# A change to a kernel

A Trainium2 kernel in raw Bass. Each change is traced through the code before it is run; then its result is given, and at the end why.

## The inputs

From the reference program:

~~~python
D_MODEL = 1024
BATCH = 1
SEQ = 256
DEPTH = 2
N_EVEN = (DEPTH + 1) // 2
N_ODD = DEPTH // 2
D_PLE = 256
D_FF = 4 * D_MODEL
DN_ALPHA = (2.0 * DEPTH) ** 0.25
DN_BETA = (8.0 * DEPTH) ** -0.25
LN_EPS = 1e-5
NEG = -1e30
A_HEADS = 4
A_DH = D_MODEL // 8
A_W = A_HEADS * A_DH
A_CONV = 4
A_CHUNK = 64
B_HEADS = 8
B_DH = 64
B_W = B_HEADS * B_DH
B_KV = 2
B_HPG = B_HEADS // B_KV
B_KVW = B_KV * B_DH
B_CMP_LEN = 32
B_CMP_STRIDE = 16
B_CMP_HID = 128
B_SEL_BLK = 64
B_SEL_N = 16
B_WIN = 512
B_QBLK = 64
C_HEADS = 8
C_DN = 128
C_DR = 64
C_DV = 128
C_QL = 512
C_KVL = 256
C_IDX_HEADS = 8
C_IDX_DH = 64
C_IDX_DR = 32
C_TOPK = 256
C_QBLK = 128
ROPE_BASE = 10000.0
EVEN_SIZES = (A_W, A_W, A_W, A_W, A_HEADS, A_HEADS, B_W, B_KVW, B_KVW, B_KVW, B_KVW, B_KVW, B_KVW, 3 * B_HEADS)
ODD_SIZES = (C_QL, C_KVL, C_DR, C_IDX_DH, C_IDX_HEADS)
N_MIXERS = 4
GROUP_W = D_MODEL // N_MIXERS
HEAD_DIM = 64
N_HEADS = GROUP_W // HEAD_DIM
D_FF_2 = 2816
FFN_RESID = 0.5
SC_WIDTH = 3
def setup_inputs(seed=0):
    out = dict(first_inputs(seed))
    for name, value in second_inputs(seed + 1).items():
        if name != "x":
            out[name + "_2"] = value
    return out
def setup_inputs(seed=0):
    import zlib
    import numpy as np
    out = dict(_drawn_inputs(seed))
    spreads = {}
    factors = {'e_a_i_b': 8.0,
     'e_a_norm': 7.669,
     'e_b_cmp_pos': 5.885,
     'e_b_g_b': 8.0,
     'o_q_norm': 6.538,
     'o_kv_norm': 8.0,
     'o_ik_g': 6.574,
     'o_ik_b': 7.288}
    for name, (base, spread) in spreads.items():
        noise = np.random.default_rng([zlib.crc32(name.encode()), seed]).standard_normal(out[name].shape)
        drawn = base * np.exp(spread * noise) if base else spread * noise
        out[name] = __import__('jax').numpy.asarray(drawn.astype(out[name].dtype))
    for name, factor in factors.items():
        out[name] = (out[name] * factor).astype(out[name].dtype)
    return out
~~~

## The kernel

This version passes the check below. Parts that the changes do not touch are left out, as marked.

~~~python
from contextlib import ExitStack
import numpy as np
from concourse import mybir
F32 = mybir.dt.float32
I32 = mybir.dt.int32
ALU = mybir.AluOpType
ACT = mybir.ActivationFunctionType
AX_X = mybir.AxisListType.X
P = 128
T = 256
D = 1024
KD = D // P
LAYERS = 2
HEAD = 64
RING = 12
UNIT = 1024
# ... lines 17 to 30 left out
SCW, CMW = 3, 31
RMS_EPS, LN_EPS = 1e-6, 1e-5
# ... lines 33 to 38 left out
ALPHA = (2.0 * LAYERS) ** 0.25
# ... lines 40 to 57 left out
LEAD, TAIL, HELD = 4, 4, 4
# ... lines 59 to 62 left out
LN1, LN2, PLE = range(3)
def columns(table):
    at, out = 0, {}
# ... lines 66 to 70 left out
COL2, NCOL2 = columns(VEC2)
# ... lines 72 to 77 left out
        self.sem, self.labels, self.marked = sem, labels, 0
# ... lines 79 to 82 left out
    def at(self, label, layer=0):
# ... lines 84 to 94 left out
class Core:
    def __init__(self, nc, ctx):
# ... lines 97 to 102 left out
        self.tmp = self.tiles("tmp", KD)
        self.cat = self.tiles("cat", KD)
        self.spare = self.sb("spare", 1)
        self.std = self.tiles("std", 2)
# ... lines 107 to 109 left out
        self.psum = ctx.enter_context(nc.psum_tensor("psum", [P, 8, 512], F32))
# ... lines 111 to 113 left out
        self.freed = self.sem("ring_units_freed")
        self.proj_ready = self.sem("proj_ready")
# ... lines 116 to 119 left out
        self.hid_ready = self.sem("hidden_ready")
        self.job_done = self.sem("strassen_products")
        self.tokens_summed = self.sem("strassen_sums_of_tokens")
        self.dve_summed = self.sem("strassen_sums_by_vector")
        self.pool_summed = self.sem("strassen_sums_by_pool")
        self.hid_summed = self.sem("strassen_sums_of_hidden")
        self.joined = self.sem("strassen_joined")
        self.first_copied = self.sem("strassen_first_copied")
        self.part_copied = self.sem("down_part_copied")
        self.silu_ready = self.sem("pair_gates")
        self.part_done = self.sem("down_parts")
        self.parts_free = self.sem("down_parts_joined")
        self.saved = self.sem("output_saved")
# ... lines 133 to 138 stand in the diff
        flat = lambda x: x.rearrange("p n t -> p (n t)")
# ... lines 140 to 143 left out
        self.shared, self.upper, self.lower = flat(self.hid), flat(self.hid_act), flat(self.rstd)
        self.copied = flat(self.std)
    def sb(self, name, width, dtype=F32):
        return self.ctx.enter_context(self.nc.sbuf_tensor(name, [P, width], dtype))[:, :]
    def tiles(self, name, n, width=T):
        return self.sb(name, n * width).rearrange("p (n t) -> p n t", n=n)
    def sem(self, name):
        return self.ctx.enter_context(self.nc.semaphore(name))
    def bank(self, i, width=T):
        return self.psum[:, i, :].rearrange("p (n t) -> p n t", t=width)
# ... lines 154 to 156 left out
    def eps(self, value):
        a = COLC["eps"][0] + EPS[value]
        return self.const[:, a:a + 1]
class Arena:
    def __init__(self, ap):
        self.ap, self.at, self.top = ap, 0, 0
    def sb(self, width):
        self.at += width
        self.top = max(self.top, self.at)
        assert self.at <= self.ap.shape[1], (self.at, self.ap.shape[1])
        return self.ap[:, self.at - width:self.at]
    def tiles(self, n, width=T):
        return self.sb(n * width).rearrange("p (n t) -> p n t", n=n)
# ... lines 170 to 173 left out
    last = None
    for i in range(KD):
        last = pe.matmul(out, unit[:, i, :], rhs[:, i, :], start=(i == 0), stop=(i == KD - 1),
                         skip_group_check=True)
# ... lines 178 to 183 left out
def pe_take(k, pe, w, split=None):
    slot = w.n["unit"] % RING
    pe.wait_ge(k.filled[slot], w.filled())
    w.n["unit"] += 1
    unit = k.ring[:, slot, :]
    return unit if split is None else unit.rearrange("p (k c) -> p k c", c=split)
def pe_hand_back(k, w, ins, units=None):
    units = w.owed if units is None else units
# ... lines 192 to 194 left out
def half(tt):
    return slice(tt * P, tt * P + P)
def border(block, layer, which):
    return (block * LAYERS + layer) * 3 + which
def pe_turn_h(k, pe, n, tt, src):
    for b in range(2):
        pe.wait_ge(k.h_scaled, (2 * n + tt) * 2 + b + 1)
        for j in range(4):
            last = pe.transpose(k.bank(2 * tt + b, P)[:, j, :], src[:, tt, b * 512 + j * P:b * 512 + j * P + P],
                                k.c("ident"))
        last.then_inc(k.h_turned, 1)
# ... lines 206 to 215 stand in the diff
                                skip_group_check=True)
                if not units and i == 0:
                    pe_hand_back(k, w, ins)
            units.append(unit)
    pe_normed(k, pe, n, 0)
    first(early)
    pe_turn_h(k, pe, n, 1, src)
    first(len(outs))
    pe_normed(k, pe, n, 1)
    w.owed += len(outs)
    for j, (out, unit) in enumerate(zip(outs, units)):
        for i in range(KD):
            last = pe.matmul(out[:, half(1)], unit[:, i, :], k.h[:, i, half(1)], start=(i == 0), stop=(i == KD - 1),
                             skip_group_check=True)
            if j and i == 0:
                pe_hand_back(k, w, last, 1)
        done(j, last)
def pe_rows(k, pe, w, units, lhs, tt, first, last):
    for j, unit in enumerate(units):
        for b in range(2):
            ins = pe.matmul(k.psum[:, 2 * tt + b, :], lhs(j)[:, half(tt)], unit[:, b * 512:b * 512 + 512],
# ... lines 237 to 243 left out
    units = [pe_take(k, pe, w) for _ in range(KD)]
# ... lines 245 to 250 left out
        last = pe.matmul(k.psum[:, 2 + b, :], lhs(KD - 1)[:, half(1)], units[-1][:, b * 512:b * 512 + 512],
                         start=False, stop=True, skip_group_check=True)
# ... lines 253 to 255 left out
class Ffn:
    def __init__(self, n):
        before = [self.shape(i) for i in range(n)]
        self.gated, self.tiles, self.ins, self.pairs, self.jobs, self.downs = self.shape(n)
        self.n, self.units = n, FFN_UNITS[n]
        self.lead0 = LEAD * n
        self.hid0 = sum(x[1] for x in before)
        self.job0 = sum(x[4] + x[5] for x in before)
        self.dve0 = sum(x[4] // 2 + x[5] for x in before)
        self.pool0 = sum(x[4] // 2 for x in before)
        self.down0 = sum(x[5] for x in before)
        self.pair0 = sum(x[3] for x in before)
        self.silu0 = sum(x[3] for x in before if x[0])
    @staticmethod
    def shape(n):
        gated = n >= 2
        tiles, ins = FF2 if gated else FF1, 1 + gated
        pairs = (tiles - LEAD) // 2
        return gated, tiles, ins, pairs, pairs * ins, tiles // 2
    def summed(self, k, i):
        if i >= self.jobs:
            return k.dve_summed, self.dve0 + self.jobs // 2 + i - self.jobs + 1
        return (k.pool_summed, self.pool0 + i // 2 + 1) if i % 2 else (k.dve_summed, self.dve0 + i // 2 + 1)
    def joined(self, i):
        return self.pair0 + i // self.ins + 1
# ... lines 281 to 298 left out
def down_sums(k, b, eng, fn, p, done):
    i = fn.jobs + p
    s = b.sums[:, i % HELD, :, :]
    eng.wait_ge(k.job_done, fn.job0 + i - HELD + 1)
    b11, b12, b21, b22 = unit_halves(k, eng, fn, i)
    eng.tensor_tensor(s[:, 0, :], b12, b11, ALU.subtract)
    eng.tensor_tensor(s[:, 2, :], b22, b12, ALU.subtract)
    eng.drain()
# ... lines 307 to 319 stand in the diff
        return last
    pe.wait_ge(k.tokens_summed, fn.n + 1)
    hs = k.h_sums
    for i in range(fn.jobs):
        a, c = pe_take(k, pe, w, P), pe_take(k, pe, w, P)
        if i == 2:
            pe.wait_ge(k.hid_ready, fn.hid0 + LEAD)
# ... lines 327 to 329 left out
        first = pe.matmul(out[:, 0, :], a[:, 0, :], k.h[:, 0, low], start=True, stop=False, skip_group_check=True)
# ... lines 331 to 340 left out
    units = {}
    def take(p):
        pe.wait_ge(*fn.summed(k, fn.jobs + p))
        pe.wait_ge(k.hid_summed, fn.down0 + p + 1)
        units[p] = pe_take(k, pe, w), pe_take(k, pe, w)
    def part(name, p):
        (a, c), s, x = units[p], b.sums[:, (fn.jobs + p) % HELD, :, :], k.x_sums[:, p % HELD, :, :]
        f1, f2 = b.hid_all[:, 2 * p, :], b.hid_all[:, 2 * p + 1, :]
        bank, lhs, rhs = {
            1: (4, f1[:, low], a[:, 0:512]), 2: (0, f2[:, low], c[:, 0:512]), 3: (1, x[:, 3, :], c[:, 512:1024]),
            4: (2, f2[:, high], s[:, 3, :]), 5: (6, x[:, 0, :], s[:, 0, :]), 6: (5, x[:, 1, :], s[:, 1, :]),
            7: (3, x[:, 2, :], s[:, 2, :])}[name]
        return pe.matmul(k.psum[:, bank, :], lhs, rhs, start=(p == 0), stop=(p == fn.downs - 1), skip_group_check=True)
# ... lines 354 to 364 left out
    for p in range(2, fn.downs - TAIL):
        take(p)
        part(1, p)
        part(2, p)
        part(3, p).then_inc(k.freed, 2)
        part(6, p)
        part(5, p)
# ... lines 372 to 411 stand in the diff
        if q >= 2:
            act.wait_ge(k.joined, fn.pair0 + q - 1)
        act.activation(b.pre[q % 2][:, :, 7, :], k.regions[:, i % 4:i % 4 + fn.ins, 0, :], ACT.Copy).then_inc(
            k.first_copied, 1)
        if not fn.gated:
            continue
        act.wait_ge(k.joined, fn.pair0 + q + 1)
        if q >= 1:
            act.wait_ge(k.hid_ready, fn.hid0 + LEAD + 2 * (q - 1))
        act.activation(k.silu[q % 2].rearrange("p (s c) -> p s c", c=P), b.pre[q % 2][:, 0, 0:4, :], ACT.Silu).then_inc(
# ... lines 422 to 428 stand in the diff
    dve.wait_ge(k.h_low, 2 * n_in + 2)
    dve.drain()
    dve.tensor_tensor(hs[:, 0, :, :], b12, b11, ALU.subtract)
    dve.tensor_tensor(hs[:, 2, :, :], b22, b12, ALU.subtract)
# ... lines 433 to 435 left out
    dve.tensor_tensor(hs[:, 3, :, :], hs[:, 1, :, :], b21, ALU.subtract).then_inc(k.tokens_summed, 1)
    in_sums(k, b, dve, fn, 0, k.dve_summed)
    for f in range(LEAD):
        dve.wait_ge(k.act_ready, fn.lead0 + f + 1)
# ... lines 440 to 447 stand in the diff
        for j in range(fn.ins):
            got, c = k.regions[:, (i + j) % 4, :, :], pre[:, j, :, :]
            dve.tensor_tensor(c[:, 0:5:4, :], bc(c[:, 7, :], 2), got[:, 1:3, :], ALU.add)
        dve.drain()
        for j in range(fn.ins):
# ... lines 453 to 461 left out
    for q in range(fn.pairs):
        pre, f = b.pre[q % 2], LEAD + 2 * q
# ... lines 464 to 469 left out
        if fn.gated:
            dve.wait_ge(k.silu_ready, fn.silu0 + q + 1)
            dve.tensor_tensor(out, k.silu[q % 2].rearrange("p (s c) -> p s c", c=P), pre[:, 1, 0:4, :],
                              ALU.mult).then_inc(k.hid_ready, 2)
        else:
            dve.drain()
            dve.scalar_tensor_tensor(out, pre[:, 0, 0:4, :], 0.0, pre[:, 0, 0:4, :], ALU.max, ALU.mult).then_inc(
                k.hid_ready, 2)
        while down < ahead - fn.jobs:
            down_sums(k, b, dve, fn, down, k.dve_summed)
# ... lines 480 to 513 stand in the diff
            pool.wait_ge(k.job_done, fn.job0 + fn.jobs + p - HELD + 1)
        pool.wait_ge(k.hid_ready, fn.hid0 + 2 * p + 2)
        f1, f2 = b.hid_all[:, 2 * p, :], b.hid_all[:, 2 * p + 1, :]
        pool.tensor_tensor(x[:, 0, :], f1[:, high], f2[:, high], ALU.add)
        pool.tensor_tensor(x[:, 2, :], f1[:, low], f1[:, high], ALU.subtract)
        pool.drain()
        pool.tensor_tensor(x[:, 1, :], x[:, 0, :], f1[:, low], ALU.subtract)
        pool.drain()
# ... lines 522 to 571 stand in the diff
    dve.drain()
# ... lines 573 to 578 stand in the diff
class Second:
    def __init__(self, k, arena):
        sb, tiles, sem = arena.sb, arena.tiles, k.sem
# ... lines 582 to 599 left out
        self.at, self.rt, self.bt, self.kt = tiles(2), tiles(2), tiles(2), tiles(2)
# ... lines 601 to 613 left out
        self.state = sb(NCHUNK * P).rearrange("p (c t i) -> p c t i", c=NCHUNK, t=2)
# ... lines 615 to 617 left out
        self.t2, self.vn = k.cat[:, 4:6, :], k.cat[:, 6:8, :]
# ... lines 619 to 625 stand in the diff
        pre = (k.tmp.rearrange("p n t -> p (n t)"), self.z[:, 4:12, :].rearrange("p n t -> p (n t)"))
# ... lines 627 to 633 stand in the diff
        tt = lambda *names: [f"{n}.{i}" for n in names for i in range(2)]
# ... lines 635 to 651 left out
    def p(self, name, i=None, n=1):
        a, b = COL2[name]
        return self.par[:, a:b] if i is None else self.par[:, a + i:a + i + n]
# ... lines 655 to 661 left out
def second_tensor(k, s, pe, w):
# ... lines 663 to 667 left out
        for half in range(2):
# ... lines 669 to 680 left out
        last.then_inc(*s.pe.mark(f"{name}.{what}"))
# ... lines 682 to 688 stand in the diff
            up = s.p("lora_up")
# ... lines 690 to 693 left out
            last.then_inc(*s.pe.mark("lora"))
# ... lines 695 to 701 stand in the diff
            pe_columns(k, pe, w, k.bank(4 + n % 4)[:, 0, :], k.h).then_inc(k.proj_ready, 1)
# ... lines 703 to 723 left out
        for i in range(2):
            for c in range(2):
                out = k.bank(3)[:, i, c * P:c * P + P]
                mm(out, k.c("headsel")[0:4, i * P:i * P + P], s.p("sg_b")[0:4, :], True, False)
                for h in (2 * i, 2 * i + 1):
                    rows, _ = head_rows(h)
# ... lines 730 to 744 left out
        def pair(left, right):
            def make(q, tt, h, out):
                rows, i = head_rows(h)
# ... lines 748 to 751 left out
        two_groups("before", [], 0, pair(s.bt, s.at))
# ... lines 753 to 787 left out
        for tt in range(2):
# ... lines 789 to 810 left out
        for tt in range(2):
# ... lines 812 to 817 left out
        for tt in range(2):
# ... lines 819 to 899 left out
def second_scalar(k, s, act, w):
# ... lines 901 to 905 left out
    def deviation(name, bank):
        act.wait_ge(*at(s.pe, f"{name}.sq"))
        act.activation(k.std[:, 0, :], k.bank(bank)[:, 0, :], ACT.Sqrt, bias=k.eps(LN_EPS),
                       scale=1.0 / T).then_inc(*s.act.mark(f"{name}.std"))
    def products(first, last):
        for t in range(first, last):
            tile, j = (0, t) if t < CMW else (1, t - CMW + OWN_TAPS)
            out = s.product[:, t % PRODUCTS, :]
            if t == 0:
                act.wait_ge(*at(s.pool, "zs0"))
                act.activation(s.zd[:, 0, :], s.zs[:, 0, 0:T], ACT.Identity, bias=s.p("cm_conv_b", 0),
                               scale=s.p("cm_conv_w", 0)).then_inc(s.product_ready, 1)
# ... lines 918 to 922 left out
            act.activation(out, s.zs[:, tile, j:j + T], ACT.Identity,
                           scale=s.p("cm_conv_w", tile * CMW + j)).then_inc(s.product_ready, 1)
# ... lines 925 to 927 left out
    flat = lambda x: x.rearrange("p n t -> p (n t)")
# ... lines 929 to 935 stand in the diff
                act.activation(proj2_out(s, n), k.bank(4 + n % 4)[:, 0, :], ACT.Copy).then_inc(k.even_out, 1)
        def sigmoid_out(n, out):
            act.wait_ge(k.proj_ready, w.value("proj", n + 1))
# ... lines 939 to 955 left out
        act.activation(s.e, s.run, ACT.Exp, scale=-DECAY)
        act.activation(s.e_inv, s.run, ACT.Exp, scale=DECAY)
        act.activation(s.e_before, s.run_before, ACT.Exp, scale=-DECAY).then_inc(*s.act.mark("decays"))
# ... lines 959 to 1004 left out
        for tt in range(2):
            act.wait_ge(*at(s.dve, f"on_stats.{tt}"))
            act.activation(s.on_std[tt], s.on_stats[tt][:, :, 1], ACT.Sqrt, bias=k.eps(GN_EPS)).then_inc(
                *s.act.mark(f"on_std.{tt}"))
        act_boundary(k, s, act, 3 * l + 1, "ffn2_pre_g", False)
# ... lines 1010 to 1016 stand in the diff
    def centre(name, src, bank):
        dve.wait_ge(*at(s.pe, f"{name}.sum"))
        dve.scalar_tensor_tensor(s.vc, bc(k.bank(bank)[:, 0, :], 2), -1.0 / T, src, ALU.mult, ALU.add).then_inc(
            *s.dve.mark(f"{name}.xc"))
    def scaled(name, gain, bias):
        dve.wait_ge(*at(s.act, f"{name}.std"))
# ... lines 1023 to 1073 left out
        now, before = s.pc_raw[:, :, 1:T + 1], s.pc_raw[:, :, 0:T]
# ... lines 1075 to 1163 left out
        for tt in range(2):
# ... lines 1165 to 1173 left out
        for tt in range(2):
# ... lines 1175 to 1227 left out
def second_pool(k, s, pool, w, params, gains):
# ... lines 1229 to 1239 left out
    def load_gain(n):
        pool.dma_start(s.gain, gains[n:n + 1, :].broadcast_to([P, D])).then_inc(s.gain_loaded, 16)
    pool.wait_ge(s.padded, 1)
    for l in range(LAYERS):
# ... lines 1244 to 1250 stand in the diff
        pool.tensor_tensor(s.zs[:, 0, CMW - 1:], s.z[:, 0, :], s.sz[:, 0, :], ALU.mult).then_inc(*s.pool.mark("zs0"))
# ... lines 1252 to 1274 left out
        pool.wait_ge(s.x_new, 2 * (3 * l + 2) + 2)
        load_gain(3 * l + 2)
        if l < LAYERS - 1:
# ... lines 1278 to 1284 stand in the diff
        a = arena
        self.par = a.sb(NCOL1)
        self.embed = self.p("embed").rearrange("p (n t) -> p n t", t=T)
        self.pos_i, self.pos = a.sb(T), a.sb(T)
# ... lines 1289 to 1301 left out
        self.cum, self.rows = a.sb(T), a.sb(T)
# ... lines 1303 to 1320 left out
        a.at = both
# ... lines 1322 to 1335 left out
        self.sel = a.sb(3 * P)
        self.o_lat = a.sb(8 * T).rearrange("p (h c t) -> p h c t", h=8, c=2)
        a.at = max(a.at, a.top)
        self.prob = [a.sb(512) for _ in range(3)]
# ... lines 1340 to 1349 stand in the diff
        self.ln_stats_ready, self.ln_std_ready = sem("ln_stats"), sem("ln_std")
        self.rows_loaded, self.residual = [sem(f"ln{i + 1}_rows_loaded") for i in range(2)], sem("ln_residual")
# ... lines 1352 to 1378 left out
    def p(self, name, i=None, n=1):
        a, b = COL1[name]
        return self.par[:, a:b] if i is None else self.par[:, a + i:a + i + n]
# ... lines 1382 to 1393 left out
        for i, (part, rhs) in enumerate(products):
# ... lines 1395 to 1408 left out
    src = k.bank(tile_bank(t))[:, 0, :]
# ... lines 1410 to 1423 left out
        self.k, self.f, self.before, self.branches, self.scale = k, f, before, branches, scale
# ... lines 1425 to 1434 left out
    def p(self, u, tt):
        n = self.keys(tt)
        return self.f.prob[u % 3][:, 0:self.branches * n].rearrange("p (b n) -> p b n", n=n)
# ... lines 1438 to 1474 left out
    def dve_prob(self, dve, u, tt, gate=None):
# ... lines 1476 to 1510 left out
    for tt in range(2):
# ... lines 1512 to 1550 left out
    for c, src in enumerate((f.gi, f.gt)):
        for tt in range(2):
# ... lines 1553 to 1603 left out
        for tt in range(2):
# ... lines 1605 to 1611 left out
        for tt in range(2):
# ... lines 1613 to 1628 left out
        for tt in range(2):
# ... lines 1630 to 1750 left out
    act.activation(f.num_std, f.num_var, ACT.Sqrt, bias=k.eps(LN_EPS)).then_inc(*f.act.mark("head_std"))
# ... lines 1752 to 1762 left out
        last = act.activation(f.hs[:, h, :], k.bank(5 if h < 2 else 2)[:, h % 2, :], ACT.Identity,
                              scale=f.p("a_norm", h))
    last.then_inc(*f.act.mark("heads"))
    act.wait_ge(*f.dve.at("cmp_max"))
    act.activation(f.pc, f.pc, ACT.Exp, scale=B_SCALE).then_inc(*f.act.mark("cmp_exp"))
# ... lines 1768 to 1824 left out
    dve.tensor_tensor(f.gt[r4, :], f.cum[r4, :], f.gl[r4, :], ALU.add).then_inc(*f.dve.mark("rows"))
    dve.wait_ge(*f.pe.at("v"))
    for tt in range(2):
        last = dve.tensor_copy(f.v[:, tt, :, 0:P], k.bank(tt, P))
# ... lines 1829 to 1840 left out
        for tt in range(2):
            dve.bn_stats(f.num_parts[:, h, tt, :], f.num[:, h, tt, 0:P])
        dve.drain()
        for tt in range(2):
# ... lines 1845 to 1892 left out
        for tt in range(2):
# ... lines 1894 to 1970 left out
    for tt in range(2):
# ... lines 1972 to 1988 left out
    pe_lead(k, pe, w, [pe_next_tile(k, pe, w) for _ in range(4)], border(0, 0, PLE), 2, k.x_tok,
            lambda n, last: last.then_inc(k.proj_ready, 1))
# ... lines 1991 to 1993 left out
    for tt in range(2):
# ... lines 1995 to 2003 left out
    for tt in range(2):
# ... lines 2005 to 2007 left out
        last = mm(k.bank(1)[:, 0, :], k.c("ones"), k.sq[:, 4 + i, :], i == 0, i == 1)
# ... lines 2009 to 2019 left out
        rows, i = head_rows(h)
# ... lines 2021 to 2043 left out
    for tt in range(2):
# ... lines 2045 to 2065 left out
        rows, i = head_rows(h)
# ... lines 2067 to 2126 left out
        last = row(i, 1)
# ... lines 2128 to 2133 left out
        src = k.bank(4 + t % 4)[:, 0, :]
        act.activation(k.sq[:, t, :], src, ACT.Square)
        act.activation(odd_tile_out(f, t), src, ACT.Identity, scale=f.p("q_norm", t) if t < 4 else 1.0).then_inc(
            k.even_out, 1)
# ... lines 2138 to 2159 left out
        last = act.activation(k.tmp[:, i:i + n, :], swapped[:, i:i + n, :], ACT.Copy)
# ... lines 2161 to 2191 left out
        last = dve.tensor_tensor(k.sq[:, t, :], out, out, ALU.mult)
# ... lines 2193 to 2206 left out
    for tt in range(2):
# ... lines 2208 to 2217 left out
        last = dve.scalar_tensor_tensor(f.ckvn[:, i, :], f.ckv[:, i, :], f.p("kv_norm", i), k.rstd[:, 0, :],
                                        ALU.mult, ALU.mult)
# ... lines 2220 to 2233 left out
        for tt, cols in enumerate((slice(0, P), slice(P, 3 * P))):
# ... lines 2235 to 2246 left out
    src = f.isc
    for r in range(TOPK // 8):
        dst = f.work[r % 2]
        for tt, cols in enumerate((slice(0, P), slice(P, 3 * P))):
            dve.max(f.top[:, tt, :], src[:, cols])
        dve.drain()
        for tt, cols in enumerate((slice(0, P), slice(P, 3 * P))):
# ... lines 2254 to 2257 left out
        src = dst
# ... lines 2259 to 2330 left out
def tail_scalar(k, f, s, act, w, layer):
    def norm(which, gain, bias):
        n = border(0, layer, which)
        act_root_table(k, act)
        for tt in range(2):
            act.wait_ge(f.ln_stats_ready, 2 * (2 * layer + which) + tt + 1)
            act.activation(f.ln_std[:, tt:tt + 1], f.ln_stats[:, tt, 1:2], ACT.Sqrt, bias=k.eps(LN_EPS)).then_inc(
                f.ln_std_ready, 1)
            act.wait_ge(k.h_turned, (2 * n + tt) * 2 + 1)
            for j in range(4):
                last = act.activation(k.h[:, j, half(tt)], k.bank(2 * tt, P)[:, j, :], ACT.Identity,
# ... lines 2342 to 2348 stand in the diff
        act.wait_ge(k.y_done, 2 * n + tt + 1)
        act.activation(f.sig[:, tt, :], k.acc_tok[:, tt, :], ACT.Sigmoid).then_inc(f.gate_ready, 1)
    gate(0)
    if layer == LAYERS - 1:
        act.wait_ge(s.params, 16)
        act.wait_ge(s.x_new, 1)
        act_rms_gained(k, s, act, n, -1, 0, f.sig[:, 0, :], "ffn1_pre_g")
        gate(1)
        act.wait_ge(s.x_new, 2)
        act_rms_gained(k, s, act, n, -1, 1, f.sig[:, 1, :], "ffn1_pre_g")
        return
    for tt in range(2):
        act.wait_ge(k.h_turned, (2 * n + tt) * 2 + 1)
        act.activation(k.h[:, 0:4, half(tt)], k.bank(2 * tt, P), ACT.Copy).then_inc(k.h_low, 1)
# ... lines 2363 to 2381 stand in the diff
            dve.reciprocal(r, f.ln_std[:, tt:tt + 1])
            dve.drain()
            for b in range(2):
                cols = slice(b * 512, b * 512 + 512)
# ... lines 2386 to 2392 stand in the diff
                last = dve.tensor_scalar(k.h[:, 4 + j, half(tt)], k.bank(2 * tt + 1, P)[:, j, :], f.p(gain, i),
# ... lines 2394 to 2400 stand in the diff
    for tt in range(2):
        dve.wait_ge(f.gate_ready, 2 * layer + tt + 1)
# ... lines 2403 to 2409 left out
        for b in range(2):
            cols = slice(b * 512, b * 512 + 512)
            dve.tensor_tensor(k.x_tok[:, tt, cols], k.x_tok[:, tt, cols], f.sig[:, tt, cols], ALU.add).then_inc(
                k.h_scaled, 1)
# ... lines 2414 to 2436 stand in the diff
        space = k.sb("space", ARENA)
# ... lines 2438 to 2441 left out
        def between(w):
            w.n["proj"] = EVEN_TILES + ODD_TILES
            w.n["even"] = w.n["odd"] = w.n["proj"] // 2
# ... lines 2445 to 2663 left out
~~~

## The check

Each version is built for the chip and then run in the instruction-level simulator with its race detector on. The run must end, and the outputs must be finite and agree with the reference within bounds. A version can fail by a data race, a semaphore race, a deadlock, NaN or inf, wrong values, a read of memory that it has not written, or a refusal by the build. The simulator fills memory that was never written with NaN and refuses most reads of bytes that still belong to an earlier tile. The race detector takes semaphore waits and drains, with what follows from them, as order. Queue order serves between TensorE's matmuls and transposes, except in the row-tile case below; on another engine it does not order a compute instruction's write after an earlier compute instruction's read, whatever the distance. It also counts as data races, when nothing orders them, two engines on one PSUM bank and 32-partition quadrant, reads included; two matmuls from different row tiles of one tiling mode into one bank and quadrant; and two Pool instructions in which different Q7 cores both read or both write the same 16 partitions, the cores being counted from each operand's start partition. A wait on an engine's compute instruction covers its earlier compute instructions. Most reads of SBUF or PSUM bytes last written under another tensor's name are refused, padding included.

## Change 1, to the kernel above

~~~diff
--- before.py
+++ after.py
@@ -133,6 +133,7 @@
         self.x_tok = self.x.rearrange("p k t -> p (k t)").rearrange("p (n c) -> p n c", n=2)
         self.h_tok = self.tmp.rearrange("p k t -> p (k t)").rearrange("p (n c) -> p n c", n=2)
         self.y_done = self.sem("stage_sum")
+        self.y_half = self.sem("stage_sum_first_half")
         self.h_scaled, self.h_turned, self.h_low, self.h_high = (self.sem(f"normed_{n}") for n in (
             "scaled", "turned", "low", "high"))
         self.acc_tok = self.psum[:, 0:4, :].rearrange("p (n b) c -> p n (b c)", n=2)
@@ -206,10 +207,12 @@
 def pe_normed(k, pe, n, tt):
     pe.wait_ge(k.h_low, 2 * n + tt + 1)
     pe.wait_ge(k.h_high, 2 * n + tt + 1)
-def pe_lead(k, pe, w, outs, n, early, src, done):
+def pe_lead(k, pe, w, outs, n, early, src, done, freed=None):
     units = []
     def first(last):
         for out in outs[len(units):last]:
+            if freed is not None and len(units) == len(outs) // 2:
+                pe.wait_ge(*freed)
             unit = pe_take(k, pe, w, P)
             for i in range(KD):
                 ins = pe.matmul(out[:, half(0)], unit[:, i, :], k.h[:, i, half(0)], start=(i == 0), stop=(i == KD - 1),
@@ -307,13 +310,14 @@
     eng.tensor_tensor(s[:, 1, :], b22, s[:, 0, :], ALU.subtract)
     eng.drain()
     eng.tensor_tensor(s[:, 3, :], s[:, 1, :], b21, ALU.subtract).then_inc(done, 1)
-def pe_ffn(k, b, pe, w, fn, n_in, n_out, early, src, turn_out=True):
+def pe_ffn(k, b, pe, w, fn, n_in, n_out, early, src, turn_out=True, freed=None):
     assert w.n["unit"] == fn.units, (w.n["unit"], fn.units)
     low, high = half(0), half(1)
     def lead_done(j, last):
         if j % fn.ins == fn.ins - 1:
             last.then_inc(k.pre_ready, 1)
-    pe_lead(k, pe, w, [k.bank(4 + f)[:, j, :] for f in range(LEAD) for j in range(fn.ins)], n_in, early, src, lead_done)
+    pe_lead(k, pe, w, [k.bank(4 + f)[:, j, :] for f in range(LEAD) for j in range(fn.ins)], n_in, early, src, lead_done,
+            freed)
     def block(out, weights, tokens):
         for i in range(4):
             last = pe.matmul(out, weights(i), tokens(i), start=(i == 0), stop=(i == 3), skip_group_check=True)
@@ -372,40 +376,41 @@
         part(7, p)
         part(4, p).then_inc(k.job_done, 1)
     last_pairs = range(fn.downs - TAIL, fn.downs)
+    pe.wait_ge(k.hid_ready, fn.hid0 + fn.tiles)
     for p in last_pairs:
-        take(p)
+        units[p] = pe_take(k, pe, w), pe_take(k, pe, w)
         last = part(1, p)
+    last.then_inc(k.part_done, 1)
+    for p in last_pairs:
+        last = part(2, p)
+    last.then_inc(k.part_done, 1)
+    for p in last_pairs:
+        pe.wait_ge(*fn.summed(k, fn.jobs + p))
+        pe.wait_ge(k.hid_summed, fn.down0 + p + 1)
+        last = part(3, p)
+        if p < fn.downs - 1:
+            last.then_inc(k.freed, 2)
     last.then_inc(k.part_done, 1)
     for name in (6, 5):
         for p in last_pairs:
             last = part(name, p)
+            if name == 6 and p == last_pairs[0]:
+                last.then_inc(k.freed, 2)
         last.then_inc(k.part_done, 1)
     for p in last_pairs:
-        last = part(2, p)
-    last.then_inc(k.part_done, 1)
-    for p in last_pairs:
-        last = part(3, p)
-        if p < fn.downs - 1:
-            last.then_inc(k.freed, 2)
-    last.then_inc(k.part_done, 1)
-    for p in last_pairs:
         last = part(7, p)
-        if p == last_pairs[0]:
-            last.then_inc(k.freed, 2)
     last.then_inc(k.part_done, 1)
     for p in last_pairs:
         if p == fn.downs - 1 and turn_out:
             pe_turn_h(k, pe, n_out, 0, k.h_tok)
         part(4, p).then_inc(k.job_done, 1)
-def act_ffn(k, b, act, fn, before_pairs=None):
+def act_ffn(k, b, act, fn):
     for f in range(LEAD):
         act.wait_ge(k.pre_ready, fn.lead0 + f + 1)
         if f >= 2:
             act.wait_ge(k.hid_ready, fn.hid0 + f - 1)
         act.activation(k.hid_act[:, f % 2, :], k.bank(4 + f)[:, 0, :], ACT.Silu if fn.gated else ACT.Relu).then_inc(
             k.act_ready, 1)
-    if before_pairs is not None:
-        before_pairs()
     for q in range(fn.pairs):
         i = q * fn.ins
         act.wait_ge(k.job_done, fn.job0 + i + fn.ins)
@@ -422,7 +427,7 @@
             k.silu_ready, 1)
     act.wait_ge(k.part_done, 6 * fn.n + 1)
     act.activation(k.copied, k.psum[:, 4, :], ACT.Copy).then_inc(k.part_copied, 1)
-def dve_ffn(k, b, dve, fn, n_in, before_pairs=None):
+def dve_ffn(k, b, dve, fn, n_in):
     low, high = half(0), half(1)
     b11, b12, b21, b22 = k.h[:, 0:4, low], k.h[:, 0:4, high], k.h[:, 4:8, low], k.h[:, 4:8, high]
     hs = k.h_sums
@@ -440,8 +445,6 @@
         dve.tensor_tensor(b.hid_all[:, f, :], k.bank(4 + f)[:, int(fn.gated), :], k.hid_act[:, f % 2, :],
                           ALU.mult).then_inc(k.hid_ready, 1)
     in_sums(k, b, dve, fn, 2, k.dve_summed)
-    if before_pairs is not None:
-        before_pairs()
     def join(q):
         pre, i = b.pre[q % 2], q * fn.ins
         dve.wait_ge(k.first_copied, fn.pair0 + q + 1)
@@ -480,34 +483,22 @@
             down += 1
     for p in range(down, fn.downs):
         down_sums(k, b, dve, fn, p, k.dve_summed)
-def dve_join_first(k, dve, fn):
+def dve_join_parts(k, dve, fn):
     at = 6 * fn.n
-    dve.wait_ge(k.part_copied, fn.n + 1)
-    dve.wait_ge(k.part_done, at + 2)
+    dve.wait_ge(k.part_done, at + 3)
+    dve.tensor_tensor(k.lower, k.copied, k.psum[:, 1, :], ALU.add)
+    dve.wait_ge(k.part_done, at + 4)
     dve.tensor_tensor(k.shared, k.copied, k.psum[:, 5, :], ALU.add)
-    dve.wait_ge(k.part_done, at + 3)
-    dve.drain()
-    dve.tensor_tensor(k.lower, k.shared, k.psum[:, 6, :], ALU.add)
-    dve.wait_ge(k.part_done, at + 4)
-    dve.tensor_tensor(k.psum[:, 0, :], k.copied, k.psum[:, 0, :], ALU.add)
-    dve.drain()
-    dve.wait_ge(k.part_done, at + 5)
-    dve.tensor_tensor(k.psum[:, 1, :], k.lower, k.psum[:, 1, :], ALU.add).then_inc(k.y_done, 1)
-    dve.drain()
-def dve_join_middle(k, dve, fn):
-    dve.wait_ge(k.part_done, 6 * fn.n + 6)
-    dve.tensor_tensor(k.upper, k.shared, k.psum[:, 3, :], ALU.add)
-    dve.drain()
-    dve.tensor_tensor(k.psum[:, 3, :], k.upper, k.psum[:, 6, :], ALU.add).then_inc(k.parts_free, 1)
-def dve_join_last(k, dve, fn):
-    dve.wait_ge(k.job_done, fn.job0 + fn.jobs + fn.downs)
-    dve.tensor_tensor(k.psum[:, 2, :], k.upper, k.psum[:, 2, :], ALU.subtract).then_inc(k.y_done, 1)
-    dve.drain()
-def pool_ffn(k, b, pool, fn, n_in):
+    dve.drain()
+    dve.tensor_tensor(k.lower, k.lower, k.psum[:, 5, :], ALU.add)
+    dve.drain()
+def pool_ffn(k, b, pool, fn, between=None):
     low, high = half(0), half(1)
-    pool.wait_ge(k.y_done, 2 * n_in + 2)
+    pool.wait_ge(k.dve_summed, fn.dve0 + 1)
     for i in range(1, fn.jobs, 2):
         in_sums(k, b, pool, fn, i, k.pool_summed)
+        if between is not None and i < 4:
+            between(i // 2)
     for p in range(fn.downs):
         x = k.x_sums[:, p % HELD, :, :]
         if p >= HELD:
@@ -522,50 +513,100 @@
         pool.tensor_tensor(x[:, 3, :], f2[:, low], x[:, 1, :], ALU.subtract).then_inc(k.hid_summed, 1)
 def act_root_table(k, act):
     act.activation(k.spare, k.eps(RMS_EPS), ACT.Sqrt)
-def act_boundary(k, s, act, n, gain, halved):
+def act_boundary(k, s, act, n, gain, halved, ffn=None):
     act_root_table(k, act)
     g = border(1, 0, n)
+    scale, eps = (4.0, 4 * RMS_EPS) if halved else (1.0, RMS_EPS)
     for tt in range(2):
-        act.wait_ge(k.y_done, 2 * g + tt + 1)
-        act.activation(s.squares, k.acc_tok[:, tt, :], ACT.Square, accum_out=s.stat[:, tt:tt + 1])
-        act.drain()
-        act.activation(s.stat[:, 2 + tt:3 + tt], s.stat[:, tt:tt + 1], ACT.Sqrt,
-                       bias=k.eps(4 * RMS_EPS if halved else RMS_EPS), scale=(4.0 if halved else 1.0) / D).then_inc(
-            s.y_std, 1)
+        if ffn is not None:
+            act.wait_ge(k.y_half, 2 * (ffn.n - 2) + tt + 1)
+            act_half_square(k, s, act, tt, s.y[:, tt * 512:tt * 512 + 512], scale, eps)
+            act.wait_ge(k.y_done, 2 * g + tt + 1)
+            act_root_of_sum(k, s, act, tt, s.y[:, (1 - tt) * 512:(1 - tt) * 512 + 512], scale).then_inc(s.y_std, 1)
+        else:
+            act.wait_ge(k.y_done, 2 * g + tt + 1)
+            act_half_square(k, s, act, tt, k.psum[:, 3 * tt, :], scale, eps, s.y_squared)
+            act.wait_ge(s.y_gained, 2 * (n // 3) + tt + 1)
+            act_root_of_sum(k, s, act, tt, k.psum[:, 1 + tt, :], scale).then_inc(s.y_std, 1)
         if gain is None:
             continue
+        act.wait_ge(s.x_half, 2 * n + tt + 1)
+        act_half_square(k, s, act, tt, k.x_tok[:, tt, tt * 512:tt * 512 + 512], 1.0, RMS_EPS)
         act.wait_ge(s.x_new, 2 * (n + 1) + tt + 1)
-        act_rms_gained(k, s, act, g, n, tt, s.squares, gain)
+        act_root_of_sum(k, s, act, tt, k.x_tok[:, tt, (1 - tt) * 512:(1 - tt) * 512 + 512], 1.0).then_inc(s.x_std, 1)
+        act_first_turned(k, s, act, g, tt, gain)
+def act_half_square(k, s, act, tt, src, scale, eps, done=None):
+    first = act.activation(s.squares[:, 0:512], src, ACT.Square, accum_out=s.stat[:, tt:tt + 1])
+    if done is not None:
+        first.then_inc(done, 1)
+    act.drain()
+    act.activation(s.stat[:, 6 + tt:7 + tt], s.stat[:, tt:tt + 1], ACT.Identity, bias=k.eps(eps), scale=scale / D)
+def act_root_of_sum(k, s, act, tt, src, scale):
+    act.activation(s.squares[:, 512:1024], src, ACT.Square, accum_out=s.stat[:, 8 + tt:9 + tt])
+    act.drain()
+    return act.activation(s.stat[:, 2 + tt:3 + tt], s.stat[:, 8 + tt:9 + tt], ACT.Sqrt, bias=s.stat[:, 6 + tt:7 + tt],
+                          scale=scale / D)
+def act_first_turned(k, s, act, g, tt, gain):
+    act.wait_ge(k.h_turned, (2 * g + tt) * 2 + 1)
+    for j in range(4):
+        last = act.activation(k.h[:, j, half(tt)], k.bank(2 * tt, P)[:, j, :], ACT.Identity, scale=s.p(gain, j))
+    last.then_inc(k.h_low, 1)
 def act_rms_gained(k, s, act, g, n, tt, junk, gain):
     act.activation(junk, k.x_tok[:, tt, :], ACT.Square, accum_out=s.stat[:, tt:tt + 1])
     act.drain()
     act.activation(s.stat[:, 2 + tt:3 + tt], s.stat[:, tt:tt + 1], ACT.Sqrt, bias=k.eps(RMS_EPS),
                    scale=1.0 / D).then_inc(s.x_std, 1)
-    act.wait_ge(k.h_turned, (2 * g + tt) * 2 + 1)
-    for j in range(4):
-        last = act.activation(k.h[:, j, half(tt)], k.bank(2 * tt, P)[:, j, :], ACT.Identity, scale=s.p(gain, j))
-    last.then_inc(k.h_low, 1)
+    act_first_turned(k, s, act, g, tt, gain)
 def dve_boundary(k, s, dve, n, gain, meanwhile=None, ffn=None):
     g = border(1, 0, n)
+    def gained(b, src):
+        cols = slice(b * 512, b * 512 + 512)
+        return dve.tensor_tensor(s.scaled[:, cols], src, s.gain[:, cols], ALU.mult)
+    def half_sum(b, left, op, right, done):
+        out = s.y[:, b * 512:b * 512 + 512]
+        dve.tensor_tensor(out, left, right, op).then_inc(done, 1)
+        dve.drain()
+        gained(b, out)
+    def last_sum():
+        dve.drain()
+        dve.tensor_tensor(s.y[:, 512:1024], k.upper, k.psum[:, 6, :], ALU.add).then_inc(k.y_half, 1)
     dve.wait_ge(s.gain_loaded, 16 * (n + 1))
     for tt in range(2):
-        if ffn is not None:
-            (dve_join_last if tt else dve_join_first)(k, dve, ffn)
+        if ffn is None:
+            dve.wait_ge(k.y_done, 2 * g + tt + 1)
+            gained(1 - tt, k.psum[:, 1 + tt, :]).then_inc(s.y_gained, 1)
+            dve.wait_ge(s.y_squared, 2 * (n // 3) + tt + 1)
+            gained(tt, k.psum[:, 3 * tt, :])
+        elif tt == 0:
+            dve.wait_ge(k.part_copied, ffn.n + 1)
+            dve.wait_ge(k.part_done, 6 * ffn.n + 2)
+            half_sum(0, k.copied, ALU.add, k.psum[:, 0, :], k.y_half)
+            dve_join_parts(k, dve, ffn)
+            dve.wait_ge(k.part_done, 6 * ffn.n + 5)
+            half_sum(1, k.lower, ALU.add, k.psum[:, 6, :], k.y_done)
+        else:
+            gained(1, s.y[:, 512:1024])
+            dve.wait_ge(k.job_done, ffn.job0 + ffn.jobs + ffn.downs)
+            half_sum(0, k.upper, ALU.subtract, k.psum[:, 2, :], k.y_done)
+        if tt == 0 and meanwhile is not None:
+            meanwhile()
         r = s.stat[:, 4 + tt:5 + tt]
         dve.wait_ge(s.y_std, 2 * n + tt + 1)
         dve.reciprocal(r, s.stat[:, 2 + tt:3 + tt])
         dve.drain()
-        dve.scalar_tensor_tensor(s.scaled, k.acc_tok[:, tt, :], r, s.gain, ALU.mult, ALU.mult)
-        if tt == 0 and meanwhile is not None:
-            meanwhile()
-        dve.drain()
-        dve.tensor_tensor(k.x_tok[:, tt, :], k.x_tok[:, tt, :], s.scaled, ALU.add).then_inc(s.x_new, 1)
+        for b, done in ((tt, s.x_half), (1 - tt, s.x_new)):
+            cols = slice(b * 512, b * 512 + 512)
+            dve.scalar_tensor_tensor(k.x_tok[:, tt, cols], s.scaled[:, cols], r, k.x_tok[:, tt, cols], ALU.mult,
+                                     ALU.add).then_inc(done, 1)
         if ffn is not None and tt == 0:
-            dve_join_middle(k, dve, ffn)
-        if gain is None:
-            continue
-        dve_rms_gained(k, s, dve, g, n, tt, gain)
-def dve_rms_gained(k, s, dve, g, n, tt, gain):
+            dve.wait_ge(k.part_done, 6 * ffn.n + 6)
+            dve.tensor_tensor(k.upper, k.shared, k.psum[:, 3, :], ALU.add)
+        turning = last_sum if ffn is not None and tt == 0 else None
+        if gain is not None:
+            dve_rms_gained(k, s, dve, g, n, tt, gain, turning)
+        elif turning is not None:
+            turning()
+def dve_rms_gained(k, s, dve, g, n, tt, gain, turning=None):
     r = s.stat[:, 4 + tt:5 + tt]
     dve.wait_ge(s.x_std, 2 * (n + 1) + tt + 1)
     dve.reciprocal(r, s.stat[:, 2 + tt:3 + tt])
@@ -573,6 +614,8 @@
     for b in range(2):
         dve.tensor_scalar(k.h_tok[:, tt, b * 512:b * 512 + 512], k.x_tok[:, tt, b * 512:b * 512 + 512], r, None,
                           ALU.mult).then_inc(k.h_scaled, 1)
+    if turning is not None:
+        turning()
     dve.wait_ge(k.h_turned, (2 * g + tt) * 2 + 2)
     dve.tensor_tensor(k.h[:, 4:8, half(tt)], k.bank(2 * tt + 1, P),
                       s.p(gain)[:, 4:8].unsqueeze(2).to_broadcast([P, 4, P]), ALU.mult).then_inc(k.h_high, 1)
@@ -619,7 +662,7 @@
         self.vn_tok = self.kk
         self.sg_wt = sb(4 * P)
         self.grown = tiles(2, HEAD)
-        self.par, self.stat, self.one_less = sb(NCOL2), sb(8), sb(2)
+        self.par, self.stat, self.one_less = sb(NCOL2), sb(10), sb(2)
         self.gain = self.z[:, 0:4, :].rearrange("p n t -> p (n t)")
         self.sums = arena.ap[:, self.at_start:self.at_start + HELD * 2048].rearrange("p (b s c) -> p b s c", b=HELD, s=4)
         self.hid_all = self.free[:, 0:FF2 * T].rearrange("p (n t) -> p n t", t=T)
@@ -627,7 +670,10 @@
         self.pre = [x.rearrange("p (j s c) -> p j s c", j=2, s=8) for x in pre]
         self.squares = k.sq[:, 0:4, :].rearrange("p n t -> p (n t)")
         self.scaled = k.sq[:, 4:8, :].rearrange("p n t -> p (n t)")
-        self.y_std, self.x_new, self.x_std = (sem(f"residual_{n}") for n in ("std", "new", "new_std"))
+        self.y_std, self.x_half, self.x_new, self.x_std = (sem(f"residual_{n}") for n in (
+            "std", "new_half", "new", "new_std"))
+        self.y_squared, self.y_gained = sem("rows_half_squared"), sem("rows_half_gained")
+        self.y = self.z[:, 4:8, :].rearrange("p n t -> p (n t)")
         self.gain_loaded = sem("post_gain_loaded")
         self.padded = sem("zeros_written")
         self.params = sem("params_loaded")
@@ -682,7 +728,7 @@
     for l in range(LAYERS):
         start = dict(w.n)
         g = border(1, l, 0)
-        pe_ffn(k, s, pe, w, Ffn(2 + 2 * l), g - 1, g, 5 if l else 4, k.h_tok)
+        pe_ffn(k, s, pe, w, Ffn(2 + 2 * l), g - 1, g, 5 if l else 4, k.h_tok, True, (k.y_half, 4 * l) if l else None)
         def low_rank():
             pe.wait_ge(*at(s.act, "lora"))
             pe.wait_ge(*at(s.dve, "lora_in"))
@@ -695,7 +741,7 @@
             pe.wait_ge(*at(s.dve, "kk_sq"))
             mm(k.psum[:, 3, :], k.c("block64"), s.kk_sq).then_inc(*s.pe.mark("kk_sum"))
         pe_lead(k, pe, w, [k.bank(4 + n)[:, 0, :] for n in range(4)], g, 3, k.h_tok,
-                lambda n, last: last.then_inc(k.proj_ready, 1))
+                lambda n, last: last.then_inc(k.proj_ready, 1), (k.y_half, 4 * l + 2))
         for n in range(4, PROJ2):
             pe.wait_ge(k.even_out if n % 2 == 0 else k.odd_out,
                        w.value("even" if n % 2 == 0 else "odd", (n - 4) // 2 + 1))
@@ -929,7 +975,7 @@
     for l in range(LAYERS):
         act_ffn(k, s, act, Ffn(2 + 2 * l))
         act.wait_ge(s.params, (l + 1) * 16)
-        act_boundary(k, s, act, 3 * l, "mix_pre_g", True)
+        act_boundary(k, s, act, 3 * l, "mix_pre_g", True, Ffn(2 + 2 * l))
         def tiles_out(first, last):
             for n in range(first, last, 2):
                 act.wait_ge(k.proj_ready, w.value("proj", n + 1))
@@ -1010,7 +1056,7 @@
         act_ffn(k, s, act, Ffn(3 + 2 * l))
         if l < LAYERS - 1:
             act.wait_ge(s.params, (l + 2) * 16)
-        act_boundary(k, s, act, 3 * l + 2, "ffn1_pre_g" if l < LAYERS - 1 else None, True)
+        act_boundary(k, s, act, 3 * l + 2, "ffn1_pre_g" if l < LAYERS - 1 else None, True, Ffn(3 + 2 * l))
 def second_vector(k, s, dve, w):
     def at(steps, label):
         return steps.at(label, l)
@@ -1244,7 +1290,7 @@
         if l > 0:
             pool.wait_ge(s.x_new, 2 * 3 * l + 2)
         load_gain(3 * l)
-        pool_ffn(k, s, pool, Ffn(2 + 2 * l), border(1, l, 0) - 1)
+        pool_ffn(k, s, pool, Ffn(2 + 2 * l))
         pool.wait_ge(s.params, (l + 1) * 16)
         pool.wait_ge(k.odd_out, w.value("odd", 5))
         pool.wait_ge(k.even_out, w.value("even", 6))
@@ -1278,7 +1324,7 @@
             pool.wait_ge(k.h_low, 2 * border(1, l, 1) + 2)
             pool.wait_ge(k.h_high, 2 * border(1, l, 1) + 2)
             pool.dma_start(s.par, params[l + 1]).then_inc(s.params, 16)
-        pool_ffn(k, s, pool, Ffn(3 + 2 * l), border(1, l, 1))
+        pool_ffn(k, s, pool, Ffn(3 + 2 * l))
 class First:
     def __init__(self, k, arena):
         sem = k.sem
@@ -1340,10 +1386,10 @@
         self.prob_t = [a.sb(512) for _ in range(2)]
         self.nmax, self.bias, self.total, self.coef = (a.tiles(4, 2) for _ in range(4))
         a.at = both
-        self.rows4 = a.tiles(4, D)
+        self.rows2 = a.tiles(2, D)
+        pre = a.sb(2048).rearrange("p (b j s c) -> p b j s c", b=2, j=1, s=8)
         self.hid_all = a.tiles(FF1)
         self.sums = a.sb(HELD * 2048).rearrange("p (b s c) -> p b s c", b=HELD, s=4)
-        pre = k.tmp.rearrange("p n t -> p (n t)").rearrange("p (b j s c) -> p b j s c", b=2, j=1, s=8)
         self.pre = [pre[:, b, :, :, :] for b in range(2)]
         self.ln_parts, self.ln_stats, self.ln_std, self.ln_rstd = a.tiles(4, 6), a.tiles(2, 2), a.sb(2), a.sb(2)
         self.sig = k.sq.rearrange("p k t -> p (k t)").rearrange("p (n c) -> p n c", n=2)
@@ -2342,7 +2388,7 @@
                                       bias=f.p(bias, layer * KD + j), scale=f.p(gain, layer * KD + j))
             last.then_inc(k.h_low, 1)
     norm(LN1, "ln1_g", "ln1_b")
-    act_ffn(k, f, act, Ffn(layer), lambda: act.wait_ge(f.residual, 2 * (2 * layer) + 2))
+    act_ffn(k, f, act, Ffn(layer))
     norm(LN2, "ln2_g", "ln2_b")
     n = border(0, layer, PLE)
     def gate(tt):
@@ -2363,19 +2409,53 @@
         if tt == 0:
             gate(1)
 def tail_vector(k, f, s, dve, w, layer):
+    fn = Ffn(layer)
+    def plus_residual(out, x, term):
+        dve.scalar_tensor_tensor(out, x, ALPHA, term, ALU.mult, ALU.add)
+        dve.drain()
+    def upper_rows(y, parts):
+        left, right = y[:, 0:512], y[:, 512:1024]
+        dve.wait_ge(f.residual, 2 * (2 * layer) + 2)
+        dve.wait_ge(k.part_copied, fn.n + 1)
+        plus_residual(left, left, k.copied)
+        dve.wait_ge(k.part_done, 6 * fn.n + 2)
+        dve.tensor_tensor(left, left, k.psum[:, 0, :], ALU.add)
+        dve.drain()
+        dve.bn_stats(parts[:, 0, :], left)
+        dve_join_parts(k, dve, fn)
+        plus_residual(right, right, k.lower)
+        dve.wait_ge(k.part_done, 6 * fn.n + 5)
+        dve.tensor_tensor(right, right, k.psum[:, 6, :], ALU.add).then_inc(k.y_done, 1)
+        dve.drain()
+        dve.bn_stats(parts[:, 1, :], right)
+    def lower_rows(y, parts):
+        left, right = y[:, 0:512], y[:, 512:1024]
+        dve.wait_ge(k.part_done, 6 * fn.n + 6)
+        dve.tensor_tensor(k.upper, k.shared, k.psum[:, 3, :], ALU.add)
+        dve.drain()
+        plus_residual(right, right, k.upper)
+        dve.tensor_tensor(right, right, k.psum[:, 6, :], ALU.add).then_inc(k.parts_free, 1)
+        plus_residual(left, left, k.upper)
+        dve.bn_stats(parts[:, 1, :], right)
     def norm(which, gain, bias):
         n = border(0, layer, which)
         if which == LN1 and layer == 0:
             dve.wait_ge(f.x_tok_loaded, 16)
         for tt in range(2):
-            if which == LN2:
-                (dve_join_last if tt else dve_join_first)(k, dve, Ffn(layer))
             y, parts, r = k.x_tok[:, tt, :], f.ln_parts[:, 2 * tt:2 * tt + 2, :], f.ln_rstd[:, tt:tt + 1]
-            dve.wait_ge(k.y_done, 2 * n + tt + 1)
-            dve.scalar_tensor_tensor(y, y, ALPHA, k.acc_tok[:, tt, :], ALU.mult, ALU.add)
-            dve.drain()
-            for b in range(2):
-                dve.bn_stats(parts[:, b, :], y[:, b * 512:b * 512 + 512])
+            if which == LN1:
+                dve.wait_ge(k.y_done, 2 * n + tt + 1)
+                dve.scalar_tensor_tensor(y, y, ALPHA, k.acc_tok[:, tt, :], ALU.mult, ALU.add)
+                dve.drain()
+                for b in range(2):
+                    dve.bn_stats(parts[:, b, :], y[:, b * 512:b * 512 + 512])
+            elif tt == 0:
+                upper_rows(y, parts)
+            else:
+                dve.wait_ge(k.job_done, fn.job0 + fn.jobs + fn.downs)
+                dve.tensor_tensor(y[:, 0:512], y[:, 0:512], k.psum[:, 2, :], ALU.subtract).then_inc(k.y_done, 1)
+                dve.drain()
+                dve.bn_stats(parts[:, 0, :], y[:, 0:512])
             dve.drain()
             dve.bn_aggr(f.ln_stats[:, tt, :], parts).then_inc(f.ln_stats_ready, 1)
             dve.wait_ge(f.ln_std_ready, 2 * (2 * layer + which) + tt + 1)
@@ -2386,7 +2466,7 @@
                 dve.tensor_scalar(k.h_tok[:, tt, cols], y[:, cols], f.ln_stats[:, tt, 0:1], r, ALU.subtract,
                                   ALU.mult).then_inc(k.h_scaled, 1)
             if which == LN2 and tt == 0:
-                dve_join_middle(k, dve, Ffn(layer))
+                lower_rows(k.x_tok[:, 1, :], f.ln_parts[:, 2:4, :])
             dve.wait_ge(k.h_turned, (2 * n + tt) * 2 + 2)
             for j in range(4):
                 i = layer * KD + 4 + j
@@ -2394,7 +2474,7 @@
                                          f.p(bias, i), ALU.mult, ALU.add)
             last.then_inc(k.h_high, 1)
     norm(LN1, "ln1_g", "ln1_b")
-    dve_ffn(k, f, dve, Ffn(layer), border(0, layer, LN1), lambda: dve.wait_ge(f.residual, 2 * (2 * layer) + 2))
+    dve_ffn(k, f, dve, Ffn(layer), border(0, layer, LN1))
     norm(LN2, "ln2_g", "ln2_b")
     n = border(0, layer, PLE)
     dve.wait_ge(f.residual, 2 * (2 * layer + 1) + 2)
@@ -2414,23 +2494,29 @@
         dve.wait_ge(k.h_turned, (2 * n + tt) * 2 + 2)
         dve.tensor_copy(k.h[:, 4:8, half(tt)], k.bank(2 * tt + 1, P)).then_inc(k.h_high, 1)
 def tail_pool(k, f, s, pool, layer, rows, params):
+    def load_rows(which):
+        for i in range(2):
+            row = 4 * layer + 2 * which + i
+            pool.dma_start(f.rows2[:, i, :], rows[row:row + 1, :].broadcast_to([P, D])).then_inc(
+                f.rows_loaded[which], 16)
+    def residual(which, tt):
+        pool.wait_ge(f.rows_loaded[which], 32 * (layer + 1))
+        pool.wait_ge(k.h_scaled, (2 * border(0, layer, which) + tt) * 2 + 2)
+        pool.tensor_tensor(k.x_tok[:, tt, :], k.h_tok[:, tt, :], f.rows2[:, 0, :], ALU.mult)
+        pool.drain()
+        pool.tensor_tensor(k.x_tok[:, tt, :], k.x_tok[:, tt, :], f.rows2[:, 1, :], ALU.add).then_inc(f.residual, 1)
     pool.wait_ge(k.y_done, 2 * border(0, layer, LN1) + 2)
-    for i in range(4):
-        pool.dma_start(f.rows4[:, i, :], rows[4 * layer + i:4 * layer + i + 1, :].broadcast_to([P, D])).then_inc(
-            f.rows_loaded[i // 2], 16)
+    load_rows(LN1)
     if layer == LAYERS - 1:
         pool.dma_start(s.par, params[0]).then_inc(s.params, 16)
-    for which in (LN1, LN2):
-        n = border(0, layer, which)
-        if which == LN2:
-            pool_ffn(k, f, pool, Ffn(layer), border(0, layer, LN1))
-        pool.wait_ge(f.rows_loaded[which], 32 * (layer + 1))
-        for tt in range(2):
-            pool.wait_ge(k.h_scaled, (2 * n + tt) * 2 + 2)
-            pool.tensor_tensor(k.x_tok[:, tt, :], k.h_tok[:, tt, :], f.rows4[:, 2 * which, :], ALU.mult)
-            pool.drain()
-            pool.tensor_tensor(k.x_tok[:, tt, :], k.x_tok[:, tt, :], f.rows4[:, 2 * which + 1, :], ALU.add).then_inc(
-                f.residual, 1)
+    def between(tt):
+        residual(LN1, tt)
+        if tt == 1:
+            pool.wait_ge(f.residual, 2 * (2 * layer) + 2)
+            load_rows(LN2)
+    pool_ffn(k, f, pool, Ffn(layer), between)
+    for tt in range(2):
+        residual(LN2, tt)
 def build(nc, x, x_tok, consts, weights, params1, rows1, positions, params2, gains2, out):
     with ExitStack() as ctx:
         k = Core(nc, ctx)
~~~

### Trace

1. Hunks in order.
- Core: new semaphore `y_half`.
- `pe_lead`/`pe_ffn`: optional `freed` wait before the unit at `len(outs) // 2`.
- `pe_ffn` tail: order is now 1, 2, 3, 6, 5, 7, 4 (banks 4, 0, 1, 5, 6, 3, 2); `hid_ready` wait added; the sum waits move to part 3.
- `act_ffn`/`dve_ffn`: `before_pairs` removed.
- Joins: three functions replaced by `dve_join_parts` (lower, shared; banks 1, 5).
- `pool_ffn`: waits on `dve_summed`; `between` hook.
- `act_boundary`/`dve_boundary`: half-row squares and sums through `s.y`, with `x_half`, `y_squared`, `y_gained`.
- `dve_rms_gained`: `turning` hook.
- Second: `stat` 10 wide, `y` = `z[:, 4:8]`.
- Callers pass `freed` and `Ffn`.
- First: `rows4` becomes `rows2` plus a 2048-wide `pre`.
- Tail: `upper_rows`, `lower_rows`, `load_rows`, `residual`.

2. PE tail. Eight units are taken for the four last pairs, within RING = 12. Does an early take free a unit before Vector has read it? The free is `last.then_inc(k.freed, 2)` on part 3, after `pe.wait_ge(*fn.summed(k, fn.jobs + p))`. Three pairs free 6 there, and the last pair's 2 ride on the first part 6, a later matmul. Total 8. `down_sums` for p = downs-1 needs `job_done` to cover p = downs-5, finished in the main loop, so no cycle forms. `hid_all` is covered by `hid_ready` at `hid0 + tiles`.

3. The sums. Old right half: copied + bank 5 + bank 6 + bank 1. New: lower = copied + bank 1, then + bank 5, then + bank 6. Old lower rows: upper + bank 6 and upper - bank 2, with upper = shared + bank 3; the new ones match. `part_done` thresholds 2 (bank 0), 3 (bank 1), 4 (bank 5), 5 (bank 6) and 6 (bank 3) follow the new issue order. Values agree.

4. `freed`. For n = 2, 3, 4, 5 each boundary adds 2 to `y_half`. The mixer lead waits `4 * l + 2`, reached after Ffn(2+2l). The next FFN at l = 1 waits 4, reached after Ffn(3). The waits precede outputs 2 of 4 and 4 of 8, each the first in bank 6, which `last_sum` reads. `last_sum` runs before Vector waits for `h_turned`, so PE is not waiting on itself. Banks 4 and 5 are read before `h_high` of tt 0, which `pe_normed` requires.

5. `parts_free` is no longer incremented in Second; its waiter is not printed. In First it still rises once per layer, after the last bank 6 read. Nothing printed conflicts.

6. First. 2048 for `rows2` plus 2048 for `pre` equals the old 4096, so no space grows and `hid_all` stays put. `pre` no longer overlays `k.tmp`, hence the `before_pairs` wait can go. `between` runs at i = 1 and 3; `load_rows(LN2)` follows `pool.wait_ge(f.residual, 2 * (2 * layer) + 2)`, 2 then 6, matching four increments per layer, so the DMA cannot overwrite rows being read. `upper_rows` waits the same count before touching `x_tok`.

7. `pool_ffn` on `dve_summed`, `dve0 + 1`: the first increment of this FFN is `in_sums(..., 0, ...)`, after Vector waited for `h_low` at `2 * n_in + 2`. That is later than the `y_done` it replaces.

8. Mixer boundary. At tt 0 Vector reads bank 1 while Scalar squares bank 0, then they swap through `y_squared` and `y_gained`; at tt 1 the banks are 2 and 3. Counts `2 * (n // 3) + tt + 1` give 1, 2, then 3, 4. No two engines share a bank. The PSUM skill page counts even two reads in one bank and quadrant as a collision; the two semaphores prevent it.

9. Scalar scratch. `stat[8 + tt]` reaches index 9 of 10. The Identity result in `stat[6 + tt]` is used as a bias after the `act.drain()` in `act_root_of_sum`. Rewrites of `stat[tt]` and `stat[8 + tt]` have a drain after the earlier read. The second reciprocal into `r` follows `x_std`, which follows `x_new`, hence the multiply-adds that read `r`.

10. `s.y` against its neighbours. It overlays `pre[1]`, last used by pair q = 7; q = 8 and `down_sums` bring drains, and `part_done` comes after all `hid_ready`. Scalar's tt 0 reads of `y` end before `y_std`, which Vector awaits before `last_sum` and before the tt 1 `half_sum`. Write-after-read across engines is closed.

11. Vector's own reads of `y`. `half_sum` writes `out`, then `dve.drain()`, then `gained(b, out)`. `last_sum` instead does `dve.drain()`, then `dve.tensor_tensor(s.y[:, 512:1024], k.upper, k.psum[:, 6, :], ALU.add).then_inc(k.y_half, 1)`, and ends. The reader is `gained(1, s.y[:, 512:1024])`, the first line of the tt 1 branch. Does anything order the pair?
With a gain (n = 0): after `last_sum` come `dve.wait_ge(k.h_turned, ...)`, one multiply into `k.h[:, 4:8, ...]`, then `gained`. No drain stands there. The `h_turned` increment comes from `pe_turn_h`, which waited on `h_scaled`, raised before `last_sum`; it says nothing about the sum. The only printed waits on `y_half` are on PE and Scalar, and none whose count covers this sum feeds that `h_turned`.
Without a gain (n = 5): `elif turning is not None: turning()` ends the tt 0 trip, and `gained(1, ...)` is the very next Vector instruction, reading the 512 columns just written. The next wait, on `job_done`, comes after it.
The Trainium skill's VectorE page says that the pipeline drain between operations does not make a same-engine read-after-write safe, and measured stale tail columns for consecutive operations without a semaphore; an intervening operation removed it on silicon. So the n = 5 pair is exposed even by that measure, and at n = 0 no wait or drain supplies the order.

12. Remaining: `scaled[:, 512:]` is rewritten at tt 1 after the tt 0 multiply-add read it; the drain in `dve_rms_gained`, or the one opening `last_sum`, lies between. `lower_rows` reads `right` after the drain inside `plus_residual`. `upper` is drained before `last_sum`.

13. Weighing. Counts, banks, ring and space hold. The one unclosed pair is `last_sum`'s write of `s.y[:, 512:1024]` and `gained`'s read of it on VectorE, present on every schedule because both sit in one queue with no wait or drain between. The forecast is a data race. The remaining doubt is whether the detector lets queue order serve for a read after a write on this engine.

Verdict before the run: it fails with a data race (chance of passing: 25 in 100).

### Result

The version failed with a data race.

~~~text
RaceCondition: Single-core race (core 0)
READ(space) without proper synchronization with prior op WRITE(space) which is DVE instruction #1065, but this READ is only synchronized with DVE instructions through #1064.
Prior Instruction I-11254 : DVE TensorTensor out=[dt.float32@space_set+5127:[[25600, 128], [1, 512]]] in=[dt.float32@hid_act_set:[[512, 128], [1, 512]], dt.float32@psum_set+3072:[[4096, 128], [1, 512]]] op=AluOpType.add  update:S[stage_sum_first_half]++1
Current Instruction I-11257 : DVE TensorTensor out=[dt.float32@sq_set+1536:[[2048, 128], [1, 512]]] in=[dt.float32@space_set+5127:[[25600, 128], [1, 512]], dt.float32@space_set+4103:[[25600, 128], [1, 512]]] op=AluOpType.mult 
~~~

## Trying a fix

Step 11 found this fault: I-11254, raising `stage_sum_first_half`, is `last_sum` writing `s.y[:, 512:1024]` at `space_set+5127`; I-11257 is `gained(1, ...)` reading it, covered only through #1064, not #1065. A drain before that reader covers both gain cases and leaves `h_high` earlier.

~~~diff
--- before.py
+++ after.py
@@ -586,4 +586,5 @@
             half_sum(1, k.lower, ALU.add, k.psum[:, 6, :], k.y_done)
         else:
+            dve.drain()
             gained(1, s.y[:, 512:1024])
             dve.wait_ge(k.job_done, ffn.job0 + ffn.jobs + ffn.downs)
~~~

The drain finishes `last_sum` before `gained(1, ...)` reads the columns, whether or not the boundary has a gain. It changes no count or address, and it cannot deadlock because it waits only for earlier Vector instructions. Other printed reads of freshly written `s.y`, `scaled` and `upper` already have drains. The remaining risk is a later race behind the first, or a left-out `meanwhile` or `parts_free` user that disagrees with the new order. Chance of passing: 80 in 100.

The patched version passed the check.

The pass confirms that ordering `last_sum` before `gained(1, ...)` removes the reported race, and that no fault the check can see lay behind it, in `meanwhile` or `parts_free` either. It does not show whether the undrained version does harm on silicon, as the check runs in the simulator. The patch cures the fault and keeps the change.

## Why change 1 failed

Queue order does not make a read after a write on VectorE safe: the message applies this rule, and the Trainium skill's VectorE page agrees. Before the change, the closing `dve.drain()` of `dve_join_last` stood between the bank 3 sum in `dve_join_middle` and the read through `k.acc_tok`.

Chip harm is unclear. The page measured one intervening Vector operation as enough, which the gained boundary has. At `n = 5` the two are adjacent, but the page's stale cases are a scalar operand and a tail read, not a full-length read.

The trace in hindsight. Step 11 decided it, with the right pair and both forms of the boundary. Step 13's "no wait or drain between" is too broad: with a gain the `h_turned` wait stands between, though, as step 11 says, it does not cover the sum. The result settles the doubt left in step 13: the detector does not let queue order serve for a read after a write on this engine, even with one operation between. Step 5 rested on a left-out waiter of `parts_free`, and step 10's pair numbers on a left-out tile count, though 2816 / 128 = 22 tiles gives 9 pairs and agrees. The pass of the patched version shows that neither hid a fault for the check.

To carry over. When a change moves a write on an engine other than TensorE, or a read of what that engine wrote, check that a drain, or a semaphore wait that covers the write, stands between the write and the first same-engine read after it, in the same loop trip or the next, on every branch.
